# A change to a kernel

A Trainium2 kernel in raw Bass. Each change is traced through the code before it is run; then its result is given, and at the end why.

## The inputs

From the reference program:

~~~python
D_MODEL = 1024
BATCH = 1
SEQ = 256
DEPTH = 2
N_MIXERS = 2
N_REC_LAYERS = (DEPTH + 1) // 2
N_ATT_LAYERS = DEPTH // 2
EPS = 1e-6
D_RNN = D_MODEL
RG_BLOCKS = 4
RG_BW = D_RNN // RG_BLOCKS
CONV_W = 4
RG_C = 8.0
H_ATT = 16
D_QK = 64
D_V = 64
D_LAT = 128
H_IDX = 8
D_IDX = 64
TOPK_MAX = 256
Q_BLOCK = 128
ATT_SCALE = D_QK ** -0.5
IDX_W_SCALE = (H_IDX ** -0.5) * (D_IDX ** -0.5)
ATT_IN_SPLITS = [H_ATT * D_QK,
                 H_ATT * D_QK + D_LAT,
                 H_ATT * D_QK + D_LAT + H_IDX * D_IDX,
                 H_ATT * D_QK + D_LAT + H_IDX * D_IDX + D_IDX]
ATT_IN_DIM = ATT_IN_SPLITS[-1] + H_IDX
NUM_BUCKETS = 32
MAX_DISTANCE = 128
MAX_EXACT = NUM_BUCKETS // 2
D_FF = 4 * D_MODEL
DEPTH_2 = 1
GRID_W = 64
CTX_LEN = 256
D_BRANCH = D_MODEL // 2
NA_HEAD_DIM = 64
NA_HEADS = D_BRANCH // NA_HEAD_DIM
WIN_ROWS = 8
WIN_COLS = 16
Q_COLS = 16
BAND_COLS = min(Q_COLS + WIN_COLS, GRID_W)
SHORT_CONV_W = 3
CONF_CONV_W = 31
N_BRANCH = 3
NEG_INF = -1e30
def setup_inputs(seed=0):
    out = dict(first_inputs(seed))
    for name, value in second_inputs(seed + 1).items():
        if name != "x":
            out[name + "_2"] = value
    return out
def setup_inputs(seed=0):
    import zlib
    import numpy as np
    out = dict(_drawn_inputs(seed))
    spreads = {}
    factors = {'rec_b_a': 8.0,
     'rec_b_x': 8.0,
     'att_kv_norm_g': 7.488,
     'ctx_2': 2.742,
     'q_norm_g_2': 8.0,
     'k_norm_g_2': 8.0,
     'rpb_2': 52.912,
     'conv_conf_b_2': 8.0,
     'ln_conf_g_2': 5.851,
     'ln_conf_b_2': 25.811}
    for name, (base, spread) in spreads.items():
        noise = np.random.default_rng([zlib.crc32(name.encode()), seed]).standard_normal(out[name].shape)
        drawn = base * np.exp(spread * noise) if base else spread * noise
        out[name] = __import__('jax').numpy.asarray(drawn.astype(out[name].dtype))
    for name, factor in factors.items():
        out[name] = (out[name] * factor).astype(out[name].dtype)
    return out
~~~

## The kernel

This version passes the check below. Parts that the changes do not touch are left out, as marked.

~~~python
from contextlib import ExitStack
import numpy as np
import concourse.bass as bass
from concourse import mybir
F32, F32R = mybir.dt.float32, mybir.dt.float32r
ALU, AF, AX = mybir.AluOpType, mybir.ActivationFunctionType, mybir.AxisListType
NRAW, NW, NTT = 3, 4, 3
FIRST = (0, 2, 1, 3, 4, 6, 5, 7)
TN = [(t, n) for t in range(2) for n in range(2)]
def order():
    p = []
    xr = [(("xr", j), ("B", "rec_w_in", 0, 1024 + 256 * j)) for j in range(4)]
# ... lines 13 to 42 left out
def ada_order(l):
    return [(i, half, which) for i in range(4 if l else 8) for half in range(2) for which in range(1 if l else 2)]
def ada_prior(l, i, half, which):
    return (i - 1 + half, 1 - half, 0) if l else (i - 1, half, which)
# ... lines 47 to 52 left out
def columns():
    at = 0
# ... lines 55 to 69 left out
        self.kind, self.width, self.at = kind, WIDTH[kind], at
def chunks():
    out, i, m, at = {}, 0, 0, 0
    for key, piece in order():
# ... lines 74 to 81 left out
        self.sem, self.made, self.prior = sem, 0, prior
# ... lines 83 to 85 left out
    def at(self, *key):
        return self.sem, self.base + self.place[key]
    def made_so_far(self):
        return self.sem, self.base + self.made
    def tick(self, *key):
        self.made += 1
        assert self.place[key] == self.made, (key, self.made)
        assert self.prior is None or self.prior.made == len(self.prior.place), key
        return self.sem, 1
# ... lines 95 to 97 left out
    def wait_ge(self, sem, value):
        if self.seen.get(sem.name, 0) < value:
            self.e.wait_ge(sem, value)
            self.seen[sem.name] = value
class Memory:
    def __init__(self, nc, stack):
# ... lines 104 to 110 left out
        at = self.top
# ... lines 112 to 130 left out
        self.AD = self.tile("AD", [128, 2, 2048])
# ... lines 132 to 140 left out
        at = self.top
# ... lines 142 to 155 left out
        self.NB = self.tile("NB", [128, 2, 512])
        at = self.top
# ... lines 158 to 163 left out
        self.GT = self.tile("GT", [128, 1024])
# ... lines 165 to 176 left out
        self.J = self.tile("J", [128, 512])
        after = self.top
# ... lines 179 to 187 stand in the diff
        self.UU = self.tile("UU", [128, 4, 256])
# ... lines 189 to 192 left out
        self.CV2 = self.tile("CV2", [128, 2, 512])
        self.YB, self.YC = ([v[:, 4 * z:4 * z + 4, :] for v in self.XB] for z in range(2))
        self.banks = stack.enter_context(nc.psum_tensor("ps", [128, 8, 512], F32))
        self.PS = [self.banks[:, i, :] for i in range(8)]
# ... lines 197 to 200 left out
    def tile(self, name, shape, dt=F32):
        n = 4
        for d in shape[1:]:
            n *= d
        at, self.top = self.top, self.top + (n + 63) // 64 * 64
        self.highest = max(self.highest, self.top)
        assert self.top <= self.nc.sbuf_usable_end, name
        return self.nc.alloc_sbuf_tensor_at(name, shape, dt, offset=at)
    def stat(self, *key, n=1):
        if key not in self.stats:
# ... lines 211 to 218 left out
    def cc(self, name, i=0, n=1):
        return self.CP[:, self.C[name] + i:self.C[name] + i + n]
def two(tensor, j):
    return tensor[:, 2 * j:2 * j + 2, :].rearrange("p c s -> p (c s)")
def weights_of(M, c, col, n):
    return M.WH[:, c.s, col:col + n], M.WL[:, c.s, col:col + n]
def columns_matmul(T, M, S, key, x, bank, xready=None, parts=((0, 0), (0, 1), (1, 0), (1, 1))):
# ... lines 226 to 238 left out
def columns_wide(T, M, S, key, bank, second=None):
# ... lines 240 to 252 left out
def tokens_matmul(T, M, pairs, x, t, bank, n, first, last, col=0):
    xh, xl = x
    dst = M.PS[bank][:, col:col + n]
    for j, (c, at, k) in enumerate(pairs):
        h, l = weights_of(M, c, at, n)
        a, b = xh[:, k, t * 128:(t + 1) * 128], xl[:, k, t * 128:(t + 1) * 128]
        T.e.matmul(dst, a, h, start=first and j == 0, stop=False)
        T.e.matmul(dst, a, l, start=False, stop=False)
        made = T.e.matmul(dst, b, h, start=False, stop=last and j == len(pairs) - 1)
# ... lines 262 to 293 left out
def first_transposes(T, M, S, t):
    T.wait_ge(*S.ident.at())
    for n in range(2):
        T.wait_ge(*S.xn.at(0, t, n))
        for k in range(4 * n, 4 * n + 4):
            made = T.e.transpose(first_turned(M, k)[:, t * 128:(t + 1) * 128], M.XN[:, t, k * 128:(k + 1) * 128], M.cc("id", 0, 128))
        made.then_inc(*S.tr.tick(0, t, n))
def ada_rows(T, M, S, l, bank):
    n = 256 if l else 512
    T.wait_ge(*S.zeros.at("on"))
    T.wait_ge(*S.adacc.at(l, *ada_order(l)[-1]))
    for which in range(1 if l else 2):
        for q in range(4):
# ... lines 307 to 318 stand in the diff
        T.e.matmul(M.PS[3][:, 0:256], M.AR[:, 0, 0:128], M.AR[:, 0, 0:256], start=True, stop=True)
    T.wait_ge(*S.zeros.at("one"))
    T.wait_ge(S.grow, 16)
    for k in range(8):
        made = T.e.matmul(M.PS[1][:, 2 * k:2 * k + 2], M.GB[0:1, 0, k * 128:(k + 1) * 128], M.AR[0:1, 1, 0:2], start=True, stop=True)
    made.then_inc(*S.gcol.tick())
    T.e.matmul(M.PS[0][:, :], M.AR[:, 0, 0:128], M.AR[:, 0, :], start=True, stop=False).then_inc(*S.warm.tick())
# ... lines 326 to 348 left out
        made = columns_matmul(T, M, S, ("xr", j), M.XA, j) if j else first_piece()
        made.then_inc(*S.freed.tick("xr", j))
    def recurrence_gates(blk):
        T.wait_ge(S.ri_in[blk // 2], 16)
        for ch in (2 * blk, 2 * blk + 1):
            T.wait_ge(*S.conv.at(ch, 3))
# ... lines 355 to 396 left out
def up_by_tokens(T, M, S, l, j, t, halves=(0, 1)):
# ... lines 398 to 403 left out
        made = tokens_matmul(T, M, [(c, k * 256, k) for k in range(4 * a, 4 * a + 4)], M.XA, t, 4 + j, 256, a == 0, a == 1, t * 256)
# ... lines 405 to 416 left out
    up_by_tokens(T, M, S, l, 1, 0, halves=(0,))
    norm_transposes(T, M, S, k, 1)
    up_by_tokens(T, M, S, l, 1, 0, halves=(1,))
# ... lines 420 to 471 left out
DOTS = ((3, 5), (0, 4), (1, 2), (3, 5))
def tensor_dsa(T, M, S):
# ... lines 474 to 488 left out
    def key_weights(n):
        T.wait_ge(S.uk, 16)
        T.wait_ge(*S.res.at("mlp0", 1, n))
        for q in range(4):
            at = n * 512 + q * 128
            made = T.e.transpose(M.PS[2 + n][:, q * 128:(q + 1) * 128], M.UK[:, at:at + 128], M.cc("id", 0, 128))
# ... lines 495 to 499 left out
    T.wait_ge(*S.res.at("mlp0", 0, 0))
# ... lines 501 to 507 stand in the diff
        T.wait_ge(*S.xl.at(k, 1, t))
        T.e.transpose(M.PS[6 + t][:, 0:128], M.KC[:, t, 0:128], M.cc("id", 0, 128))
        T.e.transpose(M.PS[6 + t][:, 128:256], M.CN[:, t, :], M.cc("id", 0, 128)).then_inc(*S.kt.tick(t))
    def dots(m):
        banks = DOTS[m]
        T.wait_ge(*S.qiev.at(m // 2))
        for t in range(2):
# ... lines 515 to 521 stand in the diff
            for hp, b in zip((0, 64), banks):
                made = T.e.matmul(M.PS[b][:, a0:a1], M.QI[hp:hp + 64, m, q0:q0 + 128], M.KI[hp:hp + 64, 0:a1 - a0],
# ... lines 524 to 527 left out
    def keys(i):
        bank = (6, 7, 0, 4)[i]
# ... lines 530 to 541 left out
        made = columns_matmul(T, M, S, ("q", j), M.XA, (3, 0, 1, 2)[j], parts=parts)
# ... lines 543 to 547 left out
        for h2 in range(2):
# ... lines 549 to 552 left out
        for h2 in range(2):
# ... lines 554 to 565 left out
    def values(m):
# ... lines 567 to 572 left out
        at = 256 * (m % 2)
        for t, c0 in ((0, 0), (1, 128)):
# ... lines 575 to 578 left out
        made.then_inc(*S.pv.tick(m))
# ... lines 580 to 629 left out
def tensor_second(T, M, S):
    free = {b: S.res.at("mlp1", b // 2, b % 2) for b in range(4)}
    free[4], free[5], free[6], free[7] = S.up.at(1, 14), S.up.at(1, 14), S.up.at(1, 15), S.up.at(1, 15)
    def take(b):
        T.wait_ge(*free[b])
        return b
# ... lines 636 to 652 left out
    def head_turn(name, s, b):
# ... lines 654 to 659 left out
        free[b] = S.hev.at(name, s)
    def final_turn(t):
        for n in range(2):
            take(6 + n)
            T.wait_ge(*S.fxn.at(t, n))
            for q in range(4):
                at = n * 512 + q * 128
                made = T.e.transpose(M.PS[6 + n][:, q * 128:(q + 1) * 128], M.XN[:, t, at:at + 128], M.cc("id", 0, 128))
            made.then_inc(*S.ftr.tick(t, n))
# ... lines 669 to 678 stand in the diff
    free[2] = S.vev.at(2)
    head_turn("nk", 2, 4)
    final_turn(0)
    tokens("nv", M.XB, 3, 1, 3, cready)
    free[3] = S.vev.at(3)
# ... lines 684 to 686 left out
    free[0] = S.hnorm.at("nk", 0)
    tokens("nk", M.XA, 1, 1, 1, fready)
    free[1] = S.hnorm.at("nk", 1)
    tokens("nv", M.XA, 0, 0, 2, fready)
    free[2] = S.vev.at(0)
    head_turn("nk", 0, 4)
    tokens("nv", M.XA, 1, 1, 3, fready)
    free[3] = S.vev.at(1)
    head_turn("nk", 1, 5)
    tokens("nq", M.XA, 0, 0, 0, fready)
    free[0] = S.hnorm.at("nq", 0)
    tokens("nq", M.XA, 1, 1, 1, fready)
    free[1] = S.hnorm.at("nq", 1)
# ... lines 700 to 705 left out
        free[b] = S.zfree(key)
    def pair_logits(m, t):
        for h2 in range(2):
# ... lines 709 to 711 left out
        for h2 in range(2):
# ... lines 713 to 717 left out
        for h2 in range(2):
# ... lines 719 to 738 left out
        free[b] = S.yat.at(m)
# ... lines 740 to 775 left out
    def branch_gate(br, n):
        banks = []
# ... lines 778 to 781 left out
        for i in range(2):
# ... lines 783 to 790 left out
            tokens_matmul(T, M, pairs, M.XA, 1, banks[1], 512, i == 0, i == 1).then_inc(*S.freed.tick(*key))
# ... lines 792 to 806 left out
    def merged_turn(q):
        b = take(6 + q % 2)
        T.wait_ge(*S.merged.at(2, q))
        for c in range(4):
            made = T.e.transpose(M.PS[b][:, c * 128:(c + 1) * 128], two(M.MAC, q)[:, c * 128:(c + 1) * 128], M.cc("id", 0, 128))
        made.then_inc(*S.mtr.tick(q))
        free[b] = S.mtl.at(q)
# ... lines 814 to 816 left out
        T.wait_ge(*S.yal.at(k))
# ... lines 818 to 846 stand in the diff
        T.wait_ge(*S.cdiag.at(t))
    T.e.matmul(M.PS[4][:, 256:512], M.cc("ones", 0, 128), M.CV2[:, 0, 0:256], start=True, stop=True).then_inc(*S.crstd.tick())
# ... lines 849 to 872 left out
        made = last_block(j, 1)
# ... lines 874 to 895 left out
def high(A, M, S, *key, halves=(0, 1), whole=True):
# ... lines 897 to 902 left out
    for a in halves:
        sl = slice(a * h, (a + 1) * h)
        A.e.copy(M.WH[:, c.s, sl], M.RAW[:, c.r, sl]).then_inc(*S.hi.tick(key, a))
def square_sum(A, M, S, src, scale, *key):
    n = src.shape[-1]
    A.wait_ge(*S.ss.made_so_far())
    A.e.activation(M.J[:, 0:n], src, AF.Square, scale=scale, accum_out=M.stat("ss", *key)).then_inc(*S.ss.tick(*key))
# ... lines 910 to 925 left out
def norm_high(A, M, S, k, t, war=None):
# ... lines 927 to 932 left out
def scalar_rec(A, M, S, D):
# ... lines 934 to 957 left out
        for ch in (2 * j, 2 * j + 1):
            A.e.activation(M.XC[:, ch, :], M.XR[:, ch, 0:256], AF.Identity, scale=M.cc("cw", ch), bias=M.cc("cb", ch)).then_inc(*S.tap0.tick(ch))
    def decays(blk):
        A.wait_ge(*S.lam.at("hb"))
        for which in range(2):
# ... lines 963 to 965 left out
            for m in range(2):
                half_bias = M.lam2("HB")[:, 8 * which + 2 * blk + m:8 * which + 2 * blk + m + 1]
                A.e.activation(dst[:, blk, m * 256:(m + 1) * 256], M.PS[b][:, m * 256:(m + 1) * 256], AF.Tanh,
                               scale=0.5, bias=half_bias).then_inc(*S.sig.tick(blk, which, m))
        A.wait_ge(*S.lam.at("pc4"))
        for name, dst, func in (("NC4", M.AT, AF.Exp), ("PC4", M.SN, AF.Tanh)):
            for m in range(2):
                A.wait_ge(*S.sig.at(blk, 0, m))
                c4 = M.lam(name)[:, 2 * blk + m:2 * blk + m + 1]
                A.e.activation(dst[:, blk, m * 256:(m + 1) * 256], M.RT[:, blk, m * 256:(m + 1) * 256], func,
                               scale=c4, bias=c4).then_inc(*S.decay.tick(blk, name, m))
# ... lines 977 to 1074 left out
        made = A.e.activation(tile[:, q * 128:(q + 1) * 128], M.PS[bank][:, q * 128:(q + 1) * 128], AF.Identity,
                              bias=M.ADA[:, kk, which:which + 1], scale=M.AB[:, which, kk:kk + 1])
    made.then_inc(*count.tick(*key))
def scalar_dsa(A, M, S):
# ... lines 1079 to 1133 left out
    for t in range(2):
        A.wait_ge(*S.kt.at(t))
        A.e.copy(M.KI[:, t * 128:(t + 1) * 128], M.PS[6 + t][:, 0:128])
        A.e.copy(M.CT[:, t * 128:(t + 1) * 128], M.PS[6 + t][:, 128:256]).then_inc(*S.kiev.tick(t))
# ... lines 1138 to 1184 left out
def scalar_second(A, M, S):
# ... lines 1186 to 1199 left out
    def head_out(name, s, b):
# ... lines 1201 to 1208 left out
        A.e.activation(dst, src, AF.Copy, scale=gain).then_inc(*S.hev.tick(name, s))
    def value(s, b):
        A.wait_ge(*(S.tok.at("nv", s) if s != 1 else S.freed.at("nv", 1)))
        A.e.copy(M.VV[:, s, :], M.PS[b][:, :]).then_inc(*S.vev.tick(s))
    def final_shift(t):
        for n in range(2):
            A.wait_ge(*S.ftr.at(t, n))
            A.wait_ge(*S.ab.at(0))
            A.wait_ge(*S.tt_free("fin", t, n))
# ... lines 1218 to 1224 stand in the diff
    high(A, M, S, "nv", 1)
# ... lines 1226 to 1248 left out
    def half_tanh(*key):
        A.wait_ge(*(S.gate.at(key[1], key[2] // 2) if key[0] == "bgate" and key[2] % 2 == 0 else S.freed.at(*key)))
        A.wait_ge(*S.tt_free(*key))
        A.e.activation(M.TT[:, S.tt[key], :], M.PS[S.bank[key]][:, :], AF.Tanh, scale=0.5).then_inc(*S.half.tick(*key))
    def plain(scale, *key):
        A.wait_ge(*S.freed.at(*key))
        A.wait_ge(*S.tt_free(*key))
        A.e.activation(M.TT[:, S.tt[key], :], M.PS[S.bank[key]][:, :], AF.Copy, scale=scale).then_inc(*S.plain.tick(*key))
    def exps(m, t):
        for h2 in range(2):
            A.wait_ge(*S.nttr.at(m, t, h2))
            A.e.activation(M.LG2[:, h2, :], M.LG2[:, h2, :], AF.Exp, bias=M.stat("nnm", m, t, h2), scale=-1.0,
                           accum_out=M.stat("nsum", m, t, h2)).then_inc(*S.nex.tick(m, t, h2))
        for h2 in range(2):
            A.wait_ge(*S.nrec.at(m, t, h2))
            A.e.activation(M.LG2[:, h2, :], M.LG2[:, h2, :], AF.Copy, scale=M.stat("nrc", m, t, h2)).then_inc(*S.npn.tick(m, t, h2))
    def turned(m, t):
        for h2 in range(2):
# ... lines 1267 to 1274 stand in the diff
        A.wait_ge(*S.yat.at(m))
        A.e.copy(M.YA[0][:, m, :], M.TT[:, S.tt["ya", m], 0:256]).then_inc(*S.yah.tick(m))
    def conv_first(j):
        A.wait_ge(*S.glu.at(j))
        for ch in (2 * j, 2 * j + 1):
            A.e.activation(M.UU[:, ch, :], M.GLP[:, ch, 0:256], AF.Identity, scale=M.cc("fw", ch), bias=M.cc("fb", ch)).then_inc(*S.utap0.tick(ch))
    def short_first(j):
        A.wait_ge(*S.cvp.at(j))
        for ch in (2 * j, 2 * j + 1):
            A.e.activation(M.CVO[:, ch, :], M.CVP[:, ch, 0:256], AF.Copy, scale=M.cc("sw", ch)).then_inc(*S.stap0.tick(ch))
    def ys_high(j):
        A.wait_ge(*S.ys.at(j))
        A.wait_ge(*S.freed.at("nv", 1))
        A.e.copy(two(M.YB[0], j), two(M.CVO, j)).then_inc(*S.ysh.tick(j))
# ... lines 1289 to 1340 left out
    high(A, M, S, "bout", 1, 0)
    ys_high(1)
# ... lines 1343 to 1348 stand in the diff
        A.wait_ge(*S.tt_free("ct", j))
        A.e.activation(M.TT[:, S.tt["ct", j], :], two(M.UU, j), AF.Tanh, scale=0.5).then_inc(*S.ctz.tick(j))
    def conformer_high(j):
        A.wait_ge(*S.yc.at(j))
        A.e.copy(two(M.YC[0], j), two(M.UU, j)).then_inc(*S.ych.tick(j))
    def merged_high(q):
        A.wait_ge(*S.mtr.at(q))
        A.e.activation(M.MT[0][:, q // 2 * 4:q // 2 * 4 + 4, q % 2 * 128:(q % 2 + 1) * 128], M.PS[6 + q % 2][:, :].rearrange("p (c s) -> p c s", c=4),
                       AF.Copy, scale=0.5).then_inc(*S.mth.tick(q))
# ... lines 1358 to 1363 left out
    high(A, M, S, "bgate", 0, 0)
# ... lines 1365 to 1371 stand in the diff
    high(A, M, S, "bgate", 0, 2)
    half_tanh("bgate", 0, 1)
# ... lines 1374 to 1421 left out
def mean_square(D, M, S, k, t):
    D.e.tensor_scalar(M.stat("var", k, t), M.stat("ss", k, t, 0), M.stat("ss", k, t, 1), 1e-6, ALU.add, ALU.add).then_inc(*S.var.tick(k, t))
# ... lines 1424 to 1429 left out
        D.e.scalar_tensor_tensor(out=M.XN[:, t, sl], in0=M.X[:, t, sl], scalar=M.stat("rstd", k, t), in1=M.GB[:, k % 2, sl],
                                 op0=ALU.mult, op1=ALU.mult).then_inc(*S.xn.tick(k, t, n))
# ... lines 1432 to 1437 left out
def residual(D, M, S, stage, last, t, n):
    D.wait_ge(*(S.freed.at(*last) if (t, n) == (1, 1) else S.acc.at(stage, t, n)))
    sl = slice(n * 512, (n + 1) * 512)
    D.e.tensor_tensor(M.X[:, t, sl], M.PS[2 * t + n][:, :], M.X[:, t, sl], ALU.add).then_inc(*S.res.tick(stage, t, n))
# ... lines 1442 to 1493 left out
    D.e.scalar_tensor_tensor(out=M.CS[:, 1, :], in0=M.CS[:, 0, :], scalar=1.0, in1=M.CP[:, M.C["c"]:M.C["c"] + 16],
                             op0=ALU.add, op1=ALU.mult).then_inc(*S.silu.tick())
# ... lines 1496 to 1498 left out
def vector_rec(D, M, S):
# ... lines 1500 to 1506 left out
        made = D.e.memset(M.EO[:, which, which:which + 1], 1.0)
# ... lines 1508 to 1527 left out
        D.e.scalar_tensor_tensor(out=M.XA[1][:, k, :], in0=first_turned(M, k), scalar=M.stat("gcol", n=16)[:, 2 * k:2 * k + 1],
                                 in1=M.XA[0][:, k, :].bitcast(F32), op0=ALU.mult, op1=ALU.subtract).then_inc(*S.xl.tick(0, k))
# ... lines 1530 to 1533 left out
    def taps(j):
        for k in range(1, 4):
            for ch in (2 * j, 2 * j + 1):
                D.wait_ge(*(S.tap0.at(ch) if k == 1 else S.conv.at(ch, k - 1)))
                D.e.scalar_tensor_tensor(out=M.XC[:, ch, :], in0=M.XR[:, ch, k:k + 256], scalar=M.cc("cw", 8 * k + ch),
                                         in1=M.XC[:, ch, :], op0=ALU.mult, op1=ALU.add).then_inc(*S.conv.tick(ch, k))
    def drive(blk):
# ... lines 1541 to 1544 left out
        D.e.scalar_tensor_tensor(out=M.SN[:, blk, :], in0=M.RT[:, blk, :], scalar=1.0, in1=M.SN[:, blk, :],
                                 op0=ALU.add, op1=ALU.mult).then_inc(*S.drive.tick(blk))
        D.e.scalar_tensor_tensor(out=M.IT[:, blk, :], in0=M.IT[:, blk, :], scalar=1.0, in1=two(M.XC, blk),
                                 op0=ALU.add, op1=ALU.mult).then_inc(*S.ix.tick(blk))
# ... lines 1549 to 1566 left out
    def scan(j):
        D.wait_ge(*S.forced.at(j))
        for m in range(2):
            at = slice(m * 256, (m + 1) * 256)
            D.e.tensor_tensor_scan(M.XR[:, 2 * j + m, 0:256], M.AT[:, j, at], M.IT[:, j, at], 0.0, ALU.mult, ALU.add).then_inc(*S.scan.tick(j, m))
# ... lines 1572 to 1597 left out
    gated_low(2)
    gated(3)
# ... lines 1600 to 1615 stand in the diff
        at = 2 * i + half
        D.wait_ge(S.aw[at % 3], 16 * (at // 3 + 1 + (len(range(at % 3, 16, 3)) if l else 0)))
        src = M.AWS[l][at % 3]
        k = 2 * i + half if l else i
# ... lines 1620 to 1632 stand in the diff
def modulated_split(D, M, S, tile, x, made, high_count, low_count, t, n):
    D.wait_ge(*made)
# ... lines 1635 to 1639 left out
def vector_mlp(D, M, S, l, stage, last):
    k = 1 + 2 * l
    def square(j):
        D.wait_ge(*S.relu.at(l, j))
        if j >= 2:
# ... lines 1645 to 1647 left out
            D.e.tensor_tensor(r, M.banks[:, b:b + 2, 0:256], r, ALU.add).then_inc(*S.up.tick(l, j))
# ... lines 1649 to 1651 left out
        D.e.scalar_tensor_tensor(out=M.SQ[:, j % 2, :], in0=M.RL[:, j % 2, :], scalar=0.0, in1=M.RL[:, j % 2, :],
                                 op0=ALU.max, op1=ALU.mult).then_inc(*S.sq.tick(l, j))
# ... lines 1654 to 1677 left out
    hidden_low(1)
    sums(1, 1)
# ... lines 1680 to 1685 stand in the diff
        if l and j in (7, 11):
            context_split(j // 4 - 1)
# ... lines 1688 to 1701 left out
def vector_dsa(D, M, S):
    residual_norm(D, M, S, "mlp0", ("down", 0, 15), 2, ("ckv", 0), ("ckv", 1), ("qi", 0))
    def latent_variance(t):
        D.wait_ge(*S.ss.at("kv", t))
        D.e.tensor_scalar(M.stat("var", "kv", t), M.stat("ss", "kv", t), 1.0 / 128, 1e-6, ALU.mult, ALU.add).then_inc(*S.var.tick("kv", t))
    def latent_norm(t):
        D.wait_ge(*S.rstd.at("kv", t))
        D.e.scalar_tensor_tensor(out=M.CN[:, t, :], in0=M.KC[:, t, 128:256], scalar=M.stat("rstd", "kv", t), in1=M.cc("gkv", 0, 128),
                                 op0=ALU.mult, op1=ALU.mult).then_inc(*S.cn.tick(t))
# ... lines 1711 to 1716 left out
    head_weights(1)
# ... lines 1718 to 1724 stand in the diff
        for t, (a0, a1) in enumerate(SPANS):
# ... lines 1726 to 1738 left out
    for t, (a0, a1) in enumerate(SPANS):
        D.wait_ge(*S.score.at(7, t))
        D.e.tensor_tensor(M.SCO[:, a1 - 128:a1], M.SCO[:, a1 - 128:a1], M.cc("cmask", 0, 128), ALU.add).then_inc(*S.top.tick("masked", t))
# ... lines 1742 to 1753 left out
    def logits(h):
# ... lines 1755 to 1758 left out
        for t, (a0, a1) in enumerate(SPANS):
            D.e.tensor_tensor_reduce(M.LG[:, h % 4, a0:a1], M.PS[4 + h % 2][:, a0:a1], M.BI[:, h % 4, a0:a1], -1.0, 3e38,
                                     ALU.add, ALU.min, M.stat("nm", h, t)).then_inc(*S.ttr.tick(h, t))
# ... lines 1762 to 1784 left out
def vector_second(D, M, S):
# ... lines 1786 to 1802 left out
    def head_sums(name, s):
        D.wait_ge(*S.hsq.at(name, s))
        v = M.stat("hv", name, s, n=8)
        D.e.tensor_reduce(v, M.TT[:, S.tt[name, s], :].rearrange("p (h d) -> p h d", h=8), AX.X, ALU.add).then_inc(*S.hsum.tick(name, s))
        D.wait_ge(*S.hsum.at(name, s))
        D.e.tensor_scalar(v, v, 1.0 / 64, 1e-6, ALU.mult, ALU.add).then_inc(*S.hvar.tick(name, s))
# ... lines 1809 to 1824 left out
    final_norm(1)
# ... lines 1826 to 1832 stand in the diff
    head_norm("nk", 2, 0)
    second_norm(1)
    head_sums("nk", 3)
    for i in range(2):
        D.e.memset(M.NB[:, i, 256:512], 0.0).then_inc(*S.nbz.tick(i))
    D.wait_ge(S.rest, 16)
    D.e.tensor_scalar(M.stat("qg"), M.cc("qg"), 0.125, None, ALU.mult).then_inc(*S.qgain.tick())
# ... lines 1840 to 1866 left out
    def taps(n):
        for ch, k in left[:n]:
            D.wait_ge(*(S.utap0.at(ch) if k == 1 else S.tap.at(ch, k - 1)))
            D.e.scalar_tensor_tensor(out=M.UU[:, ch, :], in0=M.GLP[:, ch, k:k + 256], scalar=M.cc("fw", 4 * k + ch),
                                     in1=M.UU[:, ch, :], op0=ALU.mult, op1=ALU.add).then_inc(*S.tap.tick(ch, k))
        del left[:n]
    def glu(j):
# ... lines 1874 to 1876 left out
        D.e.scalar_tensor_tensor(out=M.GLP[:, 2 * j:2 * j + 2, 15:271], in0=b, scalar=1.0, in1=a, op0=ALU.add, op1=ALU.mult).then_inc(*S.glu.tick(j))
    def silu_twice(dst, *key):
        D.wait_ge(*S.half.at(*key))
        D.e.scalar_tensor_tensor(out=dst, in0=M.TT[:, S.tt[key], :], scalar=1.0, in1=M.PS[S.bank[key]][:, :],
                                 op0=ALU.add, op1=ALU.mult).then_inc(*S.silu2.tick(*key))
    def pair(m, t):
        for h2 in range(2):
# ... lines 1884 to 1891 left out
        for h2 in range(2):
# ... lines 1893 to 1899 left out
        D.e.scalar_tensor_tensor(out=M.TT[:, S.tt["ya", m], 0:256], in0=M.PS[S.bank["pv", m]][:, 0:256], scalar=0.5,
                                 in1=M.AZ[:, m, :], op0=ALU.mult, op1=ALU.mult).then_inc(*S.yat.tick(m))
# ... lines 1902 to 1918 left out
        for ch in (2 * j, 2 * j + 1):
# ... lines 1920 to 1925 left out
        D.e.scalar_tensor_tensor(out=two(M.CVO, j), in0=two(M.CVO, j), scalar=0.5, in1=M.TT[:, S.tt["sz", j], :],
                                 op0=ALU.mult, op1=ALU.mult).then_inc(*S.ys.tick(j))
# ... lines 1928 to 1989 left out
    def gated(br, q):
# ... lines 1991 to 1994 left out
        if br == 1:
            if q == 0:
                D.wait_ge(*S.npv.at(3))
            D.e.scalar_tensor_tensor(out=two(M.MAC, q), in0=tile, scalar=1.0, in1=src, op0=ALU.add, op1=ALU.mult).then_inc(*S.gated.tick(br, q))
        else:
            D.e.scalar_tensor_tensor(out=tile, in0=tile, scalar=1.0, in1=src, op0=ALU.add, op1=ALU.mult).then_inc(*S.gated.tick(br, q))
    def merged(br, q):
        D.wait_ge(*S.gated.at(br, q))
        D.wait_ge(*(S.merged.at(0, q) if br == 2 else S.gated.at(1, q)))
        D.e.tensor_tensor(two(M.MAC, q), two(M.MAC, q), M.TT[:, S.tt["bgate", br, q], :], ALU.add).then_inc(*S.merged.tick(br, q))
    def centre():
        D.wait_ge(*S.mean.at())
# ... lines 2007 to 2009 left out
    def spread():
        D.wait_ge(*S.vari.at())
        D.e.tensor_scalar(M.stat("cve", n=2), M.PS[4][:, 256:260].rearrange("p (t o) -> p t o", o=2)[:, :, 0], 1e-6, None, ALU.add).then_inc(*S.cvar.tick())
# ... lines 2013 to 2015 left out
            D.e.tensor_scalar(M.CV2[:, 0, t * 128:(t + 1) * 128], M.cc("id", 0, 128), M.stat("crs", n=2)[:, t:t + 1], 512.0,
                              ALU.mult, ALU.mult).then_inc(*S.cdiag.tick(t))
    def layer_norm():
# ... lines 2019 to 2023 left out
        for j in range(2):
            D.wait_ge(*S.lnv.at(j))
            for ch in (2 * j, 2 * j + 1):
                D.e.tensor_scalar(M.UU[:, ch, :], M.UU[:, ch, :], M.cc("lg", ch), M.cc("lb", ch), ALU.mult, ALU.add).then_inc(*S.ln.tick(ch))
    def conformer_out():
        for j in range(2):
            D.wait_ge(*S.ctz.at(j))
            D.e.scalar_tensor_tensor(out=two(M.UU, j), in0=M.TT[:, S.tt["ct", j], :], scalar=1.0, in1=two(M.UU, j),
                                     op0=ALU.add, op1=ALU.mult).then_inc(*S.cu.tick(j))
        for j in range(2):
            D.wait_ge(*S.cu.at(j))
            D.wait_ge(*S.silu2.at("cz", j))
            D.e.scalar_tensor_tensor(out=two(M.UU, j), in0=two(M.UU, j), scalar=0.25, in1=two(M.AZ, j), op0=ALU.mult, op1=ALU.mult).then_inc(*S.yc.tick(j))
    def conformer_low():
        for j in range(2):
            D.wait_ge(*S.ych.at(j))
            D.e.tensor_tensor(two(M.YC[1], j), two(M.UU, j), two(M.YC[0], j).bitcast(F32), ALU.subtract).then_inc(*S.ycl.tick(j))
    def merged_low(q):
        D.wait_ge(*S.mth.at(q))
# ... lines 2043 to 2054 stand in the diff
    taps(4)
    gated(1, 0)
# ... lines 2057 to 2064 left out
    low(D, M, S, "bout", 0, 0)
    gated(1, 3)
# ... lines 2067 to 2072 stand in the diff
    merged(0, 0)
    merged(0, 1)
# ... lines 2075 to 2077 left out
    gated(0, 2)
    gated(0, 3)
# ... lines 2080 to 2085 stand in the diff
    spread_diagonal()
    low(D, M, S, "bgate", 2, 1)
    layer_norm()
    silu_twice(two(M.AZ, 1), "cz", 1)
# ... lines 2090 to 2112 left out
    for t, n in TN:
        D.wait_ge(*S.acc.at("w2", t, n))
        D.wait_ge(*S.gtev.at(n))
        D.wait_ge(*S.tt_free("o", t, n))
        for part, (at, w) in enumerate(out_parts(t, n)):
# ... lines 2118 to 2123 left out
            D.e.tensor_tensor(tile, src, M.GT[:, sl], ALU.mult).then_inc(*S.om.tick(t, n, part))
            D.wait_ge(*S.om.at(t, n, part))
            D.e.tensor_tensor(M.X[:, t, sl], M.X[:, t, sl], tile, ALU.add).then_inc(*S.ox.tick(t, n, part))
# ... lines 2127 to 2134 left out
def pool_program(P, M, S):
    P.e.memset(M.cc("id", 0, 128), 0.0).then_inc(*S.cleared.tick())
# ... lines 2137 to 2191 left out
def sync_program(Y, M, S, D):
# ... lines 2193 to 2202 left out
        at = M.CH["ri", half].at
# ... lines 2204 to 2235 left out
        for h2 in range(2):
# ... lines 2237 to 2252 left out
    at = M.ORDER.index(("q", 0))
    for key in M.ORDER[4:at]:
        if key == ("up", 0, 6):
            gain(2)
        for at in ADA_LOADS[0].get(key[2], ()) if key[:2] == ("up", 0) else ():
# ... lines 2258 to 2273 left out
    for key, heads in ((("wo", 0), ()), (("wo", 1), ()), (("wo", 2), (4, 5, 6, 7)), (("wo", 3), (8, 9, 10, 11)), (("up", 1, 0), (12, 13, 14, 15)),
                       (("up", 1, 1), ())):
# ... lines 2276 to 2278 left out
    for key in M.ORDER[M.ORDER.index(("up", 1, 2)):M.ORDER.index(("nk", 0))]:
        if key == ("up", 1, 3):
            gain(4)
        for at in ADA_LOADS[1].get(key[2], ()) if key[:2] == ("up", 1) else ():
            if at == 0:
                Y.wait_ge(*S.pv.at(7))
# ... lines 2285 to 2292 left out
    for key in M.ORDER[M.ORDER.index(("nk", 0)):]:
# ... lines 2294 to 2298 left out
        if key in grid_after:
# ... lines 2300 to 2302 left out
        for part, (at, w) in enumerate(out_parts(t, n)):
# ... lines 2304 to 2312 left out
        return self.pool if key in self.pool.place else self.vector
    def at(self, *key):
        return self.of(key).at(*key)
    def tick(self, *key):
        return self.of(key).tick(*key)
def signals(nc, stack, M):
    def count(name, keys):
        return Count(stack.enter_context(nc.semaphore("s_" + name)), [k if isinstance(k, tuple) else (k,) for k in keys])
    def then(prior, keys):
        return Count(prior.sem, [k if isinstance(k, tuple) else (k,) for k in keys], prior)
    def landed(name):
        return stack.enter_context(nc.semaphore("d_" + name))
    S = Signals()
    one = [()]
    S.xin = [landed(f"x{t}") for t in range(2)]
    S.raw = [landed(f"raw{r}") for r in range(NRAW)]
    S.g, S.bi = [landed(f"g{i}") for i in range(2)], [landed(f"bi{i}") for i in range(4)]
    S.aw = [landed(f"aw{i}") for i in range(3)]
    S.cx, S.nb = [landed(f"cx{t}") for t in range(2)], [landed(f"nb{i}") for i in range(2)]
    S.rest, S.uk, S.uv, S.out = (landed(n) for n in ("rest", "uk", "uv", "out"))
    S.grow, S.first, S.ri_in = landed("grow"), landed("first"), [landed(f"ri{i}") for i in range(2)]
    split = [(key, a) for key in M.SPLIT for a in range(2)]
    S.hi = count("hi", split)
    by_pool = [(key, a) for key, a in split if key in (("xr", 0), ("q", 2), ("q", 3))]
    S.lo = Lows(count("lo", [k for k in split if k not in by_pool]), count("lo_pool", by_pool))
    S.freed = count("freed", M.SPLIT)
    layers, blocks, heads = range(2), range(4), range(16)
    norms = [(k, t, n) for k in range(4) for t, n in TN]
    S.acc = count("acc", [(s, t, n) for s in ("rec", "mlp0", "dsa", "mlp1", "w2") for t, n in TN[:3]] + [("w2", 1, 1)])
# ... lines 2342 to 2348 stand in the diff
    S.kt = then(S.kv, range(2))
    S.dots = then(S.kt, blocks)
    S.ukt, S.kd, S.vd = count("keys_weights", range(2)), count("heads_keys", blocks), count("heads_values", [(1, 0), (1, 1), (0, 0), (0, 1)])
    S.lg, S.pt, S.pv = count("lg", range(8)), count("pt", heads), count("pv", range(8))
# ... lines 2353 to 2358 left out
    S.gate = count("gate", [(br, n) for br in (1, 0, 2) for n in range(2)])
    S.mtr = then(S.gate, blocks)
# ... lines 2361 to 2367 stand in the diff
    S.xrev, S.tap0 = count("xrev", blocks), count("tap0", range(8))
    S.sig = count("sig", [(blk, which, m) for blk in blocks for which in range(2) for m in range(2)])
    halves = [(blk, m) for blk in blocks for m in range(2)]
    S.decay = count("decays", [(blk, name, m) for blk in blocks for name in ("NC4", "PC4") for m in range(2)])
    S.sqrt = then(S.decay, blocks)
    S.gelu, S.ybh = (count(n, blocks) for n in ("gelu", "ybh"))
    S.arow = count("arow", layers)
    hidden = [(l, j) for l in layers for j in range(16)]
# ... lines 2376 to 2400 left out
    rows = [(k, t) for k in range(3) for t in range(2)]
# ... lines 2402 to 2405 left out
    S.silu = count("conditions", one)
    S.cm = then(S.silu, range(2))
    S.conv = count("conv", [(ch, k) for j in blocks for k in range(1, 4) for ch in (2 * j, 2 * j + 1)])
    S.drive, S.forced = count("drives", blocks), count("forced", blocks)
    S.ix, S.scan = count("ix", blocks), count("scan", halves)
# ... lines 2411 to 2417 stand in the diff
    S.top = then(S.score, [("masked", t) for t in range(2)] + [(w, r, t) for r in range(8) for w in ("top", "struck") for t in range(2)])
    S.mask = then(S.top, range(2))
# ... lines 2420 to 2422 left out
    S.qgain = count("constants", one)
    S.pads = then(S.qgain, one)
# ... lines 2425 to 2433 left out
    S.cvar = then(S.centred, one)
    S.cdiag = then(S.cvar, range(2))
    S.lnv = then(S.cdiag, range(2))
    S.ln = then(S.lnv, blocks)
    S.cu = then(S.ln, range(2))
# ... lines 2439 to 2445 stand in the diff
    S.ident = then(S.cleared, one)
    S.rstd = count("rstd", rows + [("kv", 0), ("kv", 1), (3, 0), (3, 1), ("ctx", 0), ("ctx", 1), ("fin", 0), ("fin", 1), ("mod", 0), ("mod", 1)])
    S.asq = count("asq", blocks)
    S.crs = then(S.asq, one)
    S.pn = count("pn", [(h, t) for h in heads for t in range(2)])
    S.hrstd = count("hrstd", by_head)
    turns = [("ga", 0), ("gb", 0), ("ga", 1), ("gb", 1), ("az", 0), ("az", 1), ("pv", 0), ("sc", 0), ("sv", 0), ("sc", 1), ("pv", 1),
             ("sv", 1), ("sb", 0), ("pv", 2), ("sz", 0), ("sb", 1), ("sz", 1), ("pv", 3)]
# ... lines 2454 to 2525 left out
def host_weights(i):
    parts = []
    for kind, name, layer, a in plan():
# ... lines 2529 to 2536 left out
        elif kind == "Q":
            if name == "w_in_2":
                k0, c0 = layer, a
# ... lines 2540 to 2550 left out
def host_constants(i):
# ... lines 2552 to 2562 left out
    sel = np.zeros((128, 8), np.float32)
# ... lines 2564 to 2589 left out
def host_biases(i):
# ... lines 2591 to 2595 left out
    c0 = np.clip(qc - 8, 0, 48)
# ... lines 2597 to 2625 left out
~~~

## The check

Each version is built for the chip and then run in the instruction-level simulator with its race detector on. The run must end, and the outputs must be finite and agree with the reference within bounds. A version can fail by a data race, a semaphore race, a deadlock, NaN or inf, wrong values, a read of memory that it has not written, or a refusal by the build. The simulator fills memory that was never written with NaN and refuses most reads of bytes that still belong to an earlier tile.

## Change 1, to the kernel above

~~~diff
--- before.py
+++ after.py
@@ -179,9 +179,10 @@
         self.CM = self.tile("CM", [128, 8, 2])
         self.EO = self.tile("EO", [128, 2, 32])
         self.AR = self.tile("AR", [128, 2, 512])
-        self.ADA = self.tile("ADA", [128, 24, 2])
+        self.ADA = self.tile("ADA", [128, 16, 2])
         self.CS = self.tile("CS", [128, 2, 16])
         self.AB = self.tile("AB", [128, 2, 8])
+        self.GR = self.tile("GR", [128, 256])
         self.PP = [self.P2[:, :, :], self.AR[:, :, :].rearrange("p a (k s) -> p (a k) s", k=2)]
         self.top = tmp
         self.GLP = self.tile("GLP", [128, 4, 286])
@@ -307,12 +308,12 @@
             made = T.e.matmul(M.PS[bank][32 * q:32 * q + 32, 0:n], M.EO[:, which, :], M.AD[:, which, q * n:(q + 1) * n],
                               start=which == 0, stop=l == 1 or which == 1)
     made.then_inc(*S.ada.tick("rows", l))
-def ada_columns(T, M, S, l, bank):
-    T.wait_ge(*S.arow.at(l))
+def ada_columns(T, M, S, bank):
+    T.wait_ge(*S.arow.at(0))
     T.wait_ge(S.rest, 16)
-    for m in range(2 if l else 4):
-        made = T.e.matmul(M.PS[bank][:, 8 * m:8 * m + 8], M.AR[:, l, m * 128:(m + 1) * 128], M.cc("sel", 0, 8), start=True, stop=True)
-    made.then_inc(*S.ada.tick("columns", l))
+    for m in range(4):
+        made = T.e.matmul(M.PS[bank][:, 8 * m:8 * m + 8], M.AR[:, 0, m * 128:(m + 1) * 128], M.cc("sel", 0, 8), start=True, stop=True)
+    made.then_inc(*S.ada.tick("columns", 0))
 def tensor_rec(T, M, S):
     T.wait_ge(*S.zeros.at("ar"))
     for i in range(2):
@@ -501,7 +502,7 @@
     ckv(1, 0)
     T.wait_ge(*S.res.at("mlp0", 0, 1))
     columns_matmul(T, M, S, ("qi", 0), M.XA, 1).then_inc(*S.freed.tick("qi", 0))
-    ada_columns(T, M, S, 0, 5)
+    ada_columns(T, M, S, 5)
     for t in range(2):
         T.wait_ge(*S.kc.at(t))
         T.wait_ge(*S.cn.at(t))
@@ -515,7 +516,7 @@
             T.wait_ge(*S.kiev.at(t))
         if m == 0:
             T.wait_ge(*S.uktev.at(1))
-            T.wait_ge(*S.adac.at(0))
+            T.wait_ge(*S.adac.at())
         elif m == 3:
             T.wait_ge(*S.rlh.at(1))
         for a0, a1, q0 in ((0, 128, 0), (128, 384, 128)):
@@ -669,10 +670,9 @@
             free[6 + n] = S.fev.at(t, n)
     take(6)
     ada_rows(T, M, S, 1, 6)
+    free[6] = S.arow.at(1)
     tokens("nk", M.XB, 2, 0, 0, cready)
     free[0] = S.hnorm.at("nk", 2)
-    ada_columns(T, M, S, 1, 6)
-    free[6] = S.adac.at(1)
     tokens("nk", M.XB, 3, 1, 1, cready)
     free[1] = S.hnorm.at("nk", 3)
     tokens("nv", M.XB, 2, 0, 2, cready)
@@ -818,29 +818,26 @@
     for n in range(2):
         branch_gate(1, n)
         branch(1, n, M.YB, short_ready)
+    T.wait_ge(*S.arow.at(1))
     for n in range(2):
         take(6 + n)
-        for q in range(4):
-            T.wait_ge(*S.gdiag.at(n, q))
-        T.e.matmul(M.PS[6 + n][:, :], M.cc("ones", 0, 128), M.NB[:, n, :], start=True, stop=True).then_inc(*S.gt.tick(n))
+    for q in (0, 2, 1, 3):
+        row = slice(32 * q, 32 * q + 1)
+        made = T.e.matmul(M.PS[6 + q // 2][:, q % 2 * 256:(q % 2 + 1) * 256], M.cc("ones", 0, 128)[row, :], M.GR[row, :], start=True, stop=True,
+                          tile_position=(32 * q, 0))
+    made.then_inc(*S.gt.tick())
+    for n in range(2):
         free[6 + n] = S.gtev.at(n)
     for n in range(2):
         branch_gate(0, n)
         branch(0, n, M.YA, attended)
     take(4)
-    for ch in range(4):
-        T.wait_ge(*S.tap.at(ch, 30))
-    for ch in range(4):
-        made = T.e.matmul(M.PS[4][:, 0:256], M.cc("ones", 0, 128), M.UU[:, ch, :], start=ch == 0, stop=ch == 3)
-    made.then_inc(*S.mean.tick())
+    T.wait_ge(*S.usum.at(1))
+    T.e.matmul(M.PS[4][:, 0:256], M.cc("ones", 0, 128), M.CV2[:, 1, 0:256], start=True, stop=True).then_inc(*S.mean.tick())
     z("cz", 0)
-    for j in range(2):
-        T.wait_ge(*S.csq.at(j))
+    T.wait_ge(*S.qsum.at(1))
     for t in range(2):
-        for ch in range(4):
-            at = (ch % 2) * 256 + t * 128
-            made = T.e.matmul(M.PS[4][:, 256 + 2 * t:258 + 2 * t], M.CV2[:, ch // 2, at:at + 128], M.cc("ones", 0, 2),
-                              start=ch == 0, stop=ch == 3)
+        made = T.e.matmul(M.PS[4][:, 256 + 2 * t:258 + 2 * t], M.CV2[:, 1, t * 128:(t + 1) * 128], M.cc("ones", 0, 2), start=True, stop=True)
     made.then_inc(*S.vari.tick())
     z("cz", 1)
     for t in range(2):
@@ -1218,7 +1215,7 @@
             modulate(A, M, S.fev, M.TT[:, S.tt["fin", t, n], :], 6 + n, n, 0, (t, n))
     squares(0)
     A.wait_ge(*S.ada.at("rows", 1))
-    A.e.copy(M.AR[:, 1, 0:256], M.PS[6][:, 0:256]).then_inc(*S.arow.tick(1))
+    A.e.copy(M.GR[:, :], M.PS[6][:, 0:256]).then_inc(*S.arow.tick(1))
     high(A, M, S, "nv", 0)
     squares(1)
     squares_again(0)
@@ -1267,8 +1264,6 @@
             A.wait_ge(*S.npt.at(m, t, h2))
             if m:
                 A.wait_ge(*S.npv.at(m - 1))
-            elif h2:
-                A.wait_ge(*S.adac.at(1))
             src = M.PS[6 + h2][:, :].rearrange("p (k q) -> p k q", k=4)
             A.e.copy(M.PP[h2][:, :, t * 128:(t + 1) * 128], src).then_inc(*S.npev.tick(m, t, h2))
     def ya_high(m):
@@ -1343,6 +1338,7 @@
     def conformer_squares():
         for j in range(2):
             A.wait_ge(*S.centred.at(j))
+            A.wait_ge(*S.mean.at())
             A.e.activation(M.CV2[:, j, :], two(M.UU, j), AF.Square).then_inc(*S.csq.tick(j))
     def conformer_tanh(j):
         A.wait_ge(*S.ln.at(2 * j + 1))
@@ -1365,7 +1361,7 @@
     half_tanh("bgate", 1, 3)
     high(A, M, S, "bgate", 0, 1)
     for n in range(2):
-        A.wait_ge(*S.gt.at(n))
+        A.wait_ge(*S.gt.at())
         A.e.activation(M.GT[:, n * 512:(n + 1) * 512], M.PS[6 + n][:, :], AF.Copy, scale=512.0).then_inc(*S.gtev.tick(n))
     high(A, M, S, "bout", 0, 0)
     half_tanh("bgate", 0, 0)
@@ -1600,16 +1596,18 @@
     low(D, M, S, "wout", 3)
     gated_low(3)
 def scales(D, M, S):
-    D.wait_ge(*S.adac.at(0))
+    D.wait_ge(*S.adac.at())
     for which in range(2):
         D.e.scalar_tensor_tensor(out=M.AB[:, which, :], in0=M.ADA[:, 8:16, which], scalar=1.0, in1=M.cc("g2", 0, 8),
                                  op0=ALU.add, op1=ALU.mult).then_inc(*S.ab.tick(which))
-def ada_out(D, M, S, l, bank):
-    D.wait_ge(*S.ada.at("columns", l))
-    c0, m = (16, 2) if l else (0, 4)
-    D.e.tensor_tensor(M.ADA[:, c0:c0 + 4 * m, :].rearrange("p (q m) w -> p m q w", m=m),
-                      M.PS[bank][:, 0:8 * m].rearrange("p (m q w) -> p m q w", m=m, w=2),
-                      M.cc("bada", 2 * c0, 8 * m).rearrange("p (q m w) -> p m q w", m=m, w=2), ALU.add).then_inc(*S.adac.tick(l))
+def ada_out(D, M, S, bank):
+    D.wait_ge(*S.ada.at("columns", 0))
+    D.e.tensor_tensor(M.ADA[:, :, :].rearrange("p (q m) w -> p m q w", m=4), M.PS[bank][:, 0:32].rearrange("p (m q w) -> p m q w", m=4, w=2),
+                      M.cc("bada", 0, 32).rearrange("p (q m w) -> p m q w", m=4, w=2), ALU.add).then_inc(*S.adac.tick())
+def gate_bias(D, M, S):
+    D.wait_ge(*S.pv.at(7))
+    for c in range(8):
+        D.e.tensor_scalar(M.AD[:, 0, c * 128:(c + 1) * 128], M.cc("id", 0, 128), M.cc("bada", 32 + 2 * c), None, ALU.mult).then_inc(*S.gbias.tick(c))
 def ada_sums(D, M, S, l, left, n):
     for key in left[:n]:
         i, half, which = key
@@ -1620,13 +1618,11 @@
         col = 0 if l else half * 1024
         dst = M.AD[:, which, col:col + 1024]
         scalar = M.CM[:, k, which:which + 1]
-        if k == 0:
+        if k == 0 and not l:
             D.wait_ge(*S.cm.at(which))
-            if l:
-                D.wait_ge(*S.pv.at(7))
             made = D.e.tensor_scalar(dst, src, scalar, None, ALU.mult)
         else:
-            D.wait_ge(*S.adacc.at(l, *ada_prior(l, *key)))
+            D.wait_ge(*(S.adacc.at(l, *ada_prior(l, *key)) if k else S.gbias.at(7)))
             made = D.e.scalar_tensor_tensor(out=dst, in0=src, scalar=scalar, in1=dst, op0=ALU.mult, op1=ALU.add)
         made.then_inc(*S.adacc.tick(l, *key))
     del left[:n]
@@ -1680,6 +1676,8 @@
     low(D, M, S, "down", l, 1)
     for j in range(2, 16):
         square(j)
+        if l and j == 2:
+            gate_bias(D, M, S)
         sums(j, 0)
         if l and j in (5, 9):
             context_scaled(j // 4 - 1)
@@ -1718,7 +1716,7 @@
     low(D, M, S, "qi", 1, halves=(0,))
     latent_norm(1)
     low(D, M, S, "qi", 1, halves=(1,))
-    ada_out(D, M, S, 0, 5)
+    ada_out(D, M, S, 5)
     scales(D, M, S)
     def score(h):
         D.wait_ge(*S.rlh.at(h))
@@ -1826,7 +1824,6 @@
     variance(D, M, S, "mod", 0)
     low(D, M, S, "nv", 1, halves=(0,))
     second_norm(0)
-    ada_out(D, M, S, 1, 6)
     head_sums("nk", 2)
     low(D, M, S, "nv", 1, halves=(1,))
     variance(D, M, S, "mod", 1)
@@ -2043,12 +2040,18 @@
         h, l = [v[:, q // 2 * 4:q // 2 * 4 + 4, q % 2 * 128:(q % 2 + 1) * 128] for v in M.MT]
         D.e.scalar_tensor_tensor(out=l, in0=M.PS[6 + q % 2][:, :].rearrange("p (c s) -> p c s", c=4), scalar=0.5, in1=h.bitcast(F32),
                                  op0=ALU.mult, op1=ALU.subtract).then_inc(*S.mtl.tick(q))
-    def gate_diagonal(n):
-        for q in range(4):
-            D.e.tensor_scalar(M.NB[:, n, q * 128:(q + 1) * 128], M.cc("id", 0, 128), M.ADA[:, 16 + 4 * n + q, 0:1], None,
-                              ALU.mult).then_inc(*S.gdiag.tick(n, q))
-    gate_diagonal(0)
-    gate_diagonal(1)
+    def channel_sums():
+        for ch in range(4):
+            D.wait_ge(*S.tap.at(ch, 30))
+        D.e.tensor_tensor(M.CV2[:, 0, :], two(M.UU, 0), two(M.UU, 1), ALU.add).then_inc(*S.usum.tick(0))
+        D.wait_ge(*S.usum.at(0))
+        D.e.tensor_tensor(M.CV2[:, 1, 0:256], M.CV2[:, 0, 0:256], M.CV2[:, 0, 256:512], ALU.add).then_inc(*S.usum.tick(1))
+    def square_sums():
+        for j in range(2):
+            D.wait_ge(*S.csq.at(j))
+        D.e.tensor_tensor(M.CV2[:, 0, :], M.CV2[:, 0, :], M.CV2[:, 1, :], ALU.add).then_inc(*S.qsum.tick(0))
+        D.wait_ge(*S.qsum.at(0))
+        D.e.tensor_tensor(M.CV2[:, 1, 0:256], M.CV2[:, 0, 0:256], M.CV2[:, 0, 256:512], ALU.add).then_inc(*S.qsum.tick(1))
     low(D, M, S, "bgate", 1, 2)
     taps(3)
     low(D, M, S, "bgate", 1, 3)
@@ -2067,6 +2070,7 @@
     taps(9)
     low(D, M, S, "bgate", 0, 2)
     taps(len(left))
+    channel_sums()
     low(D, M, S, "bgate", 0, 3)
     gated(0, 0)
     gated(0, 1)
@@ -2080,6 +2084,7 @@
     centre()
     merged(0, 2)
     merged(0, 3)
+    square_sums()
     low(D, M, S, "bgate", 2, 0)
     spread()
     silu_twice(two(M.AZ, 0), "cz", 0)
@@ -2342,7 +2347,7 @@
     S.tr, S.gcol = count("tr", norms), count("gcol", one)
     S.warm = then(S.gcol, one)
     S.ri = count("ri", [(blk, which) for blk in blocks for which in range(2)])
-    S.ada = count("ada", [(what, l) for l in layers for what in ("rows", "columns")])
+    S.ada = count("ada", [("rows", 0), ("columns", 0), ("rows", 1)])
     S.turn = count("turn", [(l, j) for l in layers for j in range(2)])
     S.ctr, S.ftr = count("ctr", TN), count("ftr", TN)
     S.kv = count("latents", one)
@@ -2361,7 +2366,7 @@
     S.mean = count("sums", one)
     S.vari = then(S.mean, one)
     S.crstd = then(S.vari, one)
-    S.gt = count("gt", range(2))
+    S.gt = count("gt", one)
     S.ss = count("ss", norms[:1] + norms[2:12] + [("kv", 0), ("kv", 1)] + norms[12:] + [(s, t, n) for s in ("ctx", "fin", "mod") for t, n in TN])
     by_block = [(0, k) for k in FIRST] + norms[4:]
     S.xh, S.ctanh, S.lamexp = count("xh", by_block), count("ctanh", one), count("lamexp", one)
@@ -2411,7 +2416,7 @@
     S.y, S.ybl, S.otl = (count(n, blocks) for n in ("y", "ybl", "otl"))
     S.res = count("res", [(s, t, n) for s in ("rec", "mlp0", "dsa", "mlp1") for t, n in TN])
     S.sq, S.htl = count("sq", hidden), count("htl", hidden)
-    S.adacc, S.adac, S.ab = count("adacc", [(l, *key) for l in layers for key in ada_order(l)]), count("adac", layers), count("ab", range(2))
+    S.adacc, S.adac, S.ab = count("adacc", [(l, *key) for l in layers for key in ada_order(l)]), count("adac", one), count("ab", range(2))
     S.cxn, S.cxh, S.cxl, S.x1, S.fxn, S.fxh, S.fxl = (count(n, TN) for n in ("cxn", "cxh", "cxl", "x1", "fxn", "fxh", "fxl"))
     S.cn, S.wi, S.nbz = (count(n, range(2)) for n in ("cn", "wi", "nbz"))
     S.score = count("score", [(h, t) for h in range(8) for t in range(2)])
@@ -2439,7 +2444,9 @@
     S.yc = then(S.cu, range(2))
     S.ycl = then(S.yc, range(2))
     S.mtl = then(S.ycl, blocks)
-    S.gdiag = count("gdiag", [(n, q) for n in range(2) for q in range(4)])
+    S.gbias = count("gbias", range(8))
+    S.usum = then(S.gbias, range(2))
+    S.qsum = then(S.usum, range(2))
     parts = [(t, n, part) for t, n in TN for part in range(len(out_parts(t, n)))]
     S.om, S.ox = count("om", parts), count("ox", parts)
     S.cleared = count("identity", one)
~~~

### Trace

1. Hunks in order.
- Memory: `ADA` goes from 24 to 16 columns; new tile `GR` [128,256].
- `ada_columns` serves layer 0 only; its caller and the `adac` waits lose an index.
- `tensor_second`: `free[6] = S.arow.at(1)`; the layer-1 columns are gone.
- `tensor_second`, later: four K=1 matmuls into banks 6 and 7 replace two on `NB`; mean and variance matmuls read `CV2[:, 1, ...]`.
- Scalar: the copy goes to `GR`; the `adac.at(1)` wait is dropped; `conformer_squares` waits `mean`; `gt.at()` replaces `gt.at(n)`.
- Vector: `ada_out` for layer 0 only; new `gate_bias`; `ada_sums` starts from `gbias`; `gate_diagonal` removed; `channel_sums` and `square_sums` added.
- Counts: `ada`, `gt`, `adac` shortened; `gbias`, then `usum`, then `qsum` on one semaphore.

2. Space. `GR` adds 1024 bytes and `ADA` falls from 192 to 128 bytes, so the region grows by 960 bytes. The tops before it are left out, so no total can be formed. `GR` lies beside `AR`, which is in use in the second stage as `PP[1]`, so the placement suits a second-stage tile. Part of what follows that region is left out.

3. Does the gate row keep its channel order? `ada_rows` for l=1 has n=256 and writes `PS[6][32q:32q+32, 0:256]` from `AD[:, 0, 256q:256q+256]`. Row 32q receives the sum for channels 256q onward through the 1.0 at `EO[:,0,0]`. The scalar copy fills all 128 partitions of `GR`, and the four quadrants were all written. Row 0 goes to bank 6 columns 0:256, row 32 to bank 6 columns 256:512, row 64 to bank 7 columns 0:256, row 96 to bank 7 columns 256:512. `GT` takes bank 6 into 0:512 and bank 7 into 512:1024. Order agrees. The scale of 512 and the `ones` operand are those of the old product.

4. Does the bias land correctly? Before, `ada_out` for l=1 read `bada` from column 32 as (q m w) with m=2, so channel block 2q+m with w=0 is column 32+2(2q+m). `gate_bias` uses `32 + 2 * c` for c=0..7 on `AD[:, 0, c*128:(c+1)*128]`: c=0 column 32, c=3 column 38, c=7 column 46. A diagonal summed over partitions gives each channel its own bias. Equal.

5. `gate_bias` order. It waits `pv.at(7)`, the wait that formerly guarded the first layer-1 write of `AD`. The vector engine passed `S.ada.at("columns", 0)` earlier, and the tensor engine waited `S.rest` before that tick, so `bada` has landed. The old layer-0 rows had read `AD` before that tick too. In `ada_sums`, key (0,0,0) has k=0 and waits `gbias.at(7)`, value 8; key (0,1,0) has prior (0,0,0); key (3,1,0) has prior (3,0,0). Each read-after-write on this engine has its semaphore.

6. Could `ada_sums` of layer 1 run before `gate_bias`, hanging the vector queue on itself? The call stands at `j == 2` before `sums(j, 0)`, while `sums(1, 1)` comes earlier. The body of `sums` is left out. The sync program starts its layer-1 ADA loads only in the loop from `("up", 1, 2)`. Nothing printed shows an earlier call.

7. Counts. `gbias` gives 1..8, `usum` 9..10, `qsum` 11..12, all ticked by the vector engine in program order, so the assertion on `prior.made` holds. `ada` ticks rows 0, columns 0, rows 1. `gt` ticks once, on q=3. The Trainium skill's TensorE page says matmuls complete in program order, so one increment covers all four. `adac` ticks once.

8. Bank 6. After `ada_rows(…, 1, 6)` the next taker waits `arow(1)`, ticked by the scalar copy that read bank 6. That copy waits only on `ada` rows 1 after `squares(0)`. The dropped `adac.at(1)` wait protected `AR[:, 1]` from `PP[1]`; no layer-1 matmul reads `AR` now, and `npt` is a later tensor tick than the remaining layer-0 reads. Closed.

9. The K=1 matmuls. Operands start at partitions 0, 32, 64, 96, both sides equal, and `tile_position=(32 * q, 0)` agrees with them. Output is 128 partitions by 256 fp32 inside one bank. Each has start=True, and nothing accumulates afterwards, so cleared bits do no harm. Is there a bank conflict? The order is q=0 (bank 6), q=2 (bank 7), q=1 (bank 6), q=3 (bank 7). Row tiles 0 and 32 both write bank 6 with no semaphore between. The skill's PSUM page states that different row tiles may not access one bank at the same time, and that matmuls on distinct row groups overlap is on the TensorE page. On silicon q=1 can start while q=0 streams. The interleave puts only one matmul between them. In `dots`, by contrast, the two row halves take different banks. Whether the simulator reports two writes of one in-order queue to disjoint columns is not stated; as byte ranges they do not overlap. The suspicion stays open.

10. Mean. `channel_sums` waits the four `tap.at(ch, 30)`, writes `CV2[:,0,:]`, waits `usum(0)`, then writes `CV2[:,1,0:256]`. The tensor engine waits `usum(1)` and sums over partitions: the same four-channel total. `CV2` is now written earlier than before; what shared its bytes is left out.

11. Variance. The scalar engine writes `CV2[:,1,:]` only after `centred` and `mean`, so the tensor read is over. `square_sums` waits both `csq`, adds in place at identical addresses, waits `qsum(0)`, then rewrites `CV2[:,1,0:256]`. The tensor engine reads that after `qsum(1)`. `spread` follows `vari`, so the diagonal overwrites `CV2[:,0,0:256]` after its last reader. Bank 4 writes at columns 256 onward come after `csq`, which follows `centred`, the end of the vector reads of the mean in that bank.

12. Could `square_sums` standing before `low("bgate", 2, 0)` deadlock? It needs `csq`; if the scalar engine first ran a `high` whose raw slot needs that low, with `NRAW` 3, there would be a cycle. Those scalar lines are left out. The old `spread` already waited on `csq` through `vari`, one low later, so the margin shrinks by one slot only.

13. Removed uses. `NB` is no longer written by `gate_diagonal` and no printed line reads such a diagonal. `ADA` columns read are 0:8 and 8:16, inside 16.

14. Weighing. Arithmetic, counts and orders close. Open are the same-bank row tiles of step 9, first in rank, then the left-out lines of steps 6 and 12. The riskiest new access is the q=1 write to bank 6 behind q=0; it closes only so far as tensor writes complete in order on disjoint columns, with `made.then_inc(*S.gt.tick())` before any reader. The forecast is a pass, with a bank conflict as the main alternative.

Verdict before the run: it passes the check (chance of passing: 66 in 100).

### Result

The version failed with a data race.

~~~text
PsumBankConflict: PSUM bank conflict (core 0): PE WRITE(ps) and the earlier PE WRITE(ps) both use PSUM bank 6, partitions 0-31, and nothing orders them: the earlier instruction is PE instruction #4300 and engine PE is only synchronized with PE instructions through #4227. PSUM collision: two Tensor Engine matmuls from different row tiles (stationary operands at SBUF partitions 0 and 32, tiling mode 32x128) write the same PSUM bank quadrant (partitions 0-127 and 0-127) without ordering. The PE array runs different row tiles of one tiling mode concurrently; on trn2 this is NRT error 1004 (PSUM_COLLISION) at 4 or more fp32 columns per matmul and silently wrong sums at 1-2 columns.
Prior Instruction I-5852 :  PE Matmult out=[dt.float32@ps_set+3072:[[4096, 128], [1, 256]]] in=[dt.float32@GR_115_set:[[256, 1], [1, 256]], dt.float32@CP_102_set+256:[[810, 1], [1, 128]]] start_tensor_calc=True stop_tensor_calc=True tile_size=(32, 128) tile_position=(0, 0) 
Current Instruction I-5854 :  PE Matmult out=[dt.float32@ps_set+3328:[[4096, 128], [1, 256]]] in=[dt.float32@GR_115_set+8192:[[256, 1], [1, 256]], dt.float32@CP_102_set+26176:[[810, 1], [1, 128]]] start_tensor_calc=True stop_tensor_calc=True tile_size=(32, 128) tile_position=(32, 0) 
~~~

## Trying a fix

Step 9 found it: #4300 (I-5852) is q=0, at columns 0:256 of bank 6, and I-5854 is q=1, at columns 256:512. PE is synchronized only through #4227. The pair q=2, q=3 repeats this in bank 7. One completion wait between the pairs must order both.

~~~diff
--- before.py
+++ after.py
@@ -823,8 +823,11 @@
         take(6 + n)
     for q in (0, 2, 1, 3):
+        if q == 1:
+            T.wait_ge(*S.gt.at(0))
         row = slice(32 * q, 32 * q + 1)
         made = T.e.matmul(M.PS[6 + q // 2][:, q % 2 * 256:(q % 2 + 1) * 256], M.cc("ones", 0, 128)[row, :], M.GR[row, :], start=True, stop=True,
                           tile_position=(32 * q, 0))
-    made.then_inc(*S.gt.tick())
+        if q > 1:
+            made.then_inc(*S.gt.tick(q - 2))
     for n in range(2):
         free[6 + n] = S.gtev.at(n)
@@ -1362,5 +1365,5 @@
     high(A, M, S, "bgate", 0, 1)
     for n in range(2):
-        A.wait_ge(*S.gt.at())
+        A.wait_ge(*S.gt.at(1))
         A.e.activation(M.GT[:, n * 512:(n + 1) * 512], M.PS[6 + n][:, :], AF.Copy, scale=512.0).then_inc(*S.gtev.tick(n))
     high(A, M, S, "bout", 0, 0)
@@ -2367,5 +2370,5 @@
     S.vari = then(S.mean, one)
     S.crstd = then(S.vari, one)
-    S.gt = count("gt", one)
+    S.gt = count("gt", range(2))
     S.ss = count("ss", norms[:1] + norms[2:12] + [("kv", 0), ("kv", 1)] + norms[12:] + [(s, t, n) for s in ("ctx", "fin", "mod") for t, n in TN])
     by_block = [(0, k) for k in FIRST] + norms[4:]
~~~

Matmuls complete in order, so the tick on q=2 covers q=0, and q=1 and q=3 start after both. Each concurrent pair uses two banks. The count is 1 on q=2 and 2 on q=3, and the scalar engine waits for 2. The self-wait needs only earlier matmuls, so it adds no cycle. No space changes. The main risk is a hidden fault in the earlier use of CV2 or the place of square_sums; a pass is likelier. Chance of passing: 80 in 100.

The patched version passed the check.

The pass confirms that one completion wait between the pairs removes the conflict. It covers bank 7 as well, whose pair no message had named. The patch cures the fault and keeps the change. It gives up the overlap of q=1 with q=2. Separate ticks on q=0 and q=2, each awaited before its bank's second write, would also do. The patched version was not run on a chip.

## Why change 1 failed

The Trainium skill's PSUM page decides the case: different row tiles may not access one PSUM bank at the same time, whatever columns they write. Before the change, one matmul over all 128 partitions of `M.NB[:, n, :]` filled each bank, so there was no second row tile. A chip would be harmed: the page measured error 1004 at four or more fp32 columns, and here there are 256.

The trace in hindsight. Step 9 listed the right pair and the right rule, then left it open with "Whether the simulator reports two writes of one in-order queue to disjoint columns is not stated; as byte ranges they do not overlap." The byte range was the wrong test, since the rule goes by bank and quadrant.

Step 14 ranked it first among the open points, yet let it close "only so far as tensor writes complete in order on disjoint columns" and forecast a pass on that ground. Completion in program order, which step 7 uses soundly for the single `gt` increment, does not stop two row groups from running concurrently. The interleaved q=2 provides no ordering by itself. In the patched version the wait on its completion does, because that completion also covers q=0.

The printed loop was enough to settle the point: it had no wait inside, and step 9 had already named the shared bank.

To carry over. When matmuls run in different row tiles of one tiling mode, check that no two of them write the same bank and quadrant of PSUM unless a wait or an explicit drain orders the later one after the earlier one's completion; disjoint columns and in-order completion do not separate them.
